# A change to a kernel

A Trainium2 kernel in raw Bass. Each change is traced through the code before it is run; then its result is given, and at the end why.

## The inputs

From the reference program:

~~~python
D_MODEL = 1024
BATCH = 1
SEQ = 512
DEPTH = 1
DEC_BATCH = 8
DEC_SEQ = 1
PAST_LEN = 4096
PAGE_SIZE = 128
HEAD_SIZE = 64
C_RWKV = D_MODEL // 2
N_RWKV_HEADS = C_RWKV // HEAD_SIZE
D_DECAY_LORA = 64
D_ICLR_LORA = 64
D_GATE_LORA = 128
GN_EPS = 64e-5
C_CONV = D_MODEL // 2
CONV_WIDTH = 31
N_MEM = 256
N_XHEADS = 4
XHEAD_DIM = D_MODEL // N_XHEADS
D_FF = -(-8 * D_MODEL // (3 * 256)) * 256
W_RWKV = 3 * C_RWKV + D_DECAY_LORA + D_ICLR_LORA + D_GATE_LORA
W_IN = W_RWKV + 2 * C_CONV + 2 * D_MODEL
NORM_EPS = 1e-6
LN_EPS = 1e-5
kernel_name = "rwkv7_conformer_gated_hybrid_step"
~~~

The reference program's inputs, by name, type and shape:

~~~text
x_prompt: float32 [1, 512, 1024]
x_sample: float32 [8, 1, 1024]
mem_prompt: float32 [1, 256, 1024]
state_rwkv: float32 [1, 8, 8, 64, 64]
state_shift: float32 [1, 8, 1792]
state_conv: float32 [1, 8, 30, 512]
cache_mem_k: float32 [1, 8, 256, 4, 256]
cache_mem_v: float32 [1, 8, 256, 4, 256]
w_in: float32 [1, 1024, 4864]
tshift_mu: float32 [1, 1792]
decay_w0: float32 [1, 512]
decay_w2: float32 [1, 64, 512]
iclr_a0: float32 [1, 512]
iclr_a2: float32 [1, 64, 512]
gate_g2: float32 [1, 128, 512]
k_k: float32 [1, 512]
k_a: float32 [1, 512]
r_k: float32 [1, 8, 64]
lnx_g: float32 [1, 512]
lnx_b: float32 [1, 512]
w_out_rwkv: float32 [1, 512, 1024]
glu_b: float32 [1, 1024]
conv_w: float32 [1, 31, 512]
conv_b: float32 [1, 512]
conv_ln_g: float32 [1, 512]
conv_ln_b: float32 [1, 512]
w_pw: float32 [1, 512, 1024]
b_pw: float32 [1, 1024]
merge_gate_b: float32 [1, 2048]
w_out: float32 [1, 1024, 1024]
g_mix_pre: float32 [1, 1024]
g_mix_post: float32 [1, 1024]
g_mem: float32 [1, 1024]
w_q: float32 [1, 1024, 1024]
w_k: float32 [1, 1024, 1024]
w_v: float32 [1, 1024, 1024]
w_o_x: float32 [1, 1024, 1024]
g_x_pre: float32 [1, 1024]
g_x_post: float32 [1, 1024]
g_ffn_pre: float32 [1, 1024]
g_ffn_post: float32 [1, 1024]
w_gate_up: float32 [1, 1024, 5632]
w_down: float32 [1, 2816, 1024]
~~~

## The kernel

This version passes the check below. Parts that the changes do not touch are left out, as marked.

~~~python
import concourse.bass as bass
from concourse import mybir
F32 = mybir.dt.float32
F32R = mybir.dt.float32r
ALU = mybir.AluOpType
ACT = mybir.ActivationFunctionType
AX = mybir.AxisListType
P = 128
D = 1024
KT = D // P
T = 512
B = 8
# ... lines 13 to 15 left out
NP = C // P
HS = 64
NC = T // HS
W_RWKV = 3 * C + 256
N_SHIFT = W_RWKV // P
# ... lines 21 to 26 stand in the diff
NORM_EPS, LN_EPS, GN_EPS = 1e-6, 1e-5, 64e-5
DECAY = -0.6065306597126334
LN_SCALE = 2.0 ** 30
LN_HALF = 10.397207708399179
VECTORS = [("decay_w0", 4), ("iclr_a0", 4), ("k_k", 4), ("k_a", 4), ("r_k", 4), ("lnx_g", 4), ("lnx_b", 4),
# ... lines 32 to 41 left out
B_O = 86
# ... lines 43 to 46 left out
TOK_S = B + T // 2
TOK = ((slice(0, TOK_S), slice(TOK_S, NT)), (slice(TOK_S, NT), slice(0, TOK_S)), (slice(0, TOK_S), slice(TOK_S, NT)))
TOK_N = ((TOK_S, NT - TOK_S), (NT - TOK_S, TOK_S), (TOK_S, NT - TOK_S))
# ... lines 50 to 86 left out
MIX_AHEAD = 5
# ... lines 88 to 95 left out
def hybrid_step_kernel(nc, A, O):
# ... lines 97 to 99 left out
    q_scratch = nc.dram_tensor("q_scratch", [B, D], F32, kind="Internal").ap()
# ... lines 101 to 125 left out
    h_hi = buf("h_hi", [P, KT, NT], F32R)
    h_lo = buf("h_lo", [P, KT, NT], F32R)
# ... lines 128 to 228 left out
    y_buf = buf("y_buf", [P, KT, NT])
# ... lines 230 to 239 left out
    stat_s = buf("stat_s", [B * XH // 2, 2, 2])
    q_tok = buf("q_tok", [B, D])
    cursor[0] -= 4 * D
    o_rows = buf("o_rows", [P, 2, B // 2 * XHD])
    cursor[0] -= 4 * B // 2 * XHD
    prob_t = buf("prob_t", [P, 2, T])
    assert cursor[0] <= small_base
    cursor[0] = attn_base
    cache = buf("cache", [P, CACHE_SLOTS, D])
    q_bc = buf("q_bc", [P, 2, D])
    cursor[0] = attn_base
    x_tok2 = buf("x_tok2", [P, T // P, D])
    xs_tok2 = buf("xs_tok2", [B, D])
    wy_hi = buf("wy_hi", [P, 2, KT, P], F32R)
    wy_lo = buf("wy_lo", [P, 2, KT, P], F32R)
    assert cursor[0] <= attn_base + 4 * D * 9
# ... lines 256 to 276 left out
    ys_tok = buf("ys_tok", [B, D])
    def y_tok(j):
        return w_raw[:, j].rearrange("p k c -> p (k c)")
    ps = nc.alloc_psum_tensor("ps", [P, 8, 512], F32)
    def sem(name):
        return nc.alloc_semaphore(name)
    w_landed = [sem(f"w_landed{i}") for i in range(RAW_SLOTS)]
    w_hi_ready, w_lo_ready, block_done = sem("w_hi_ready"), sem("w_lo_ready"), sem("block_done")
    out_taken = [sem("out_taken0"), sem("out_taken1")]
# ... lines 286 to 295 left out
    class Norm:
        squares, stats, rsqrt, scaled, hi, lo = (norm_squares, norm_stats, norm_rsqrt, norm_scaled, norm_hi, norm_lo)
# ... lines 298 to 332 left out
    def weights(b):
        if b == B_K:
            return kx_hi[:, :], kx_lo[:, :]
        if B_K < b < B_MIX:
            n = (b - B_K - 1) % 3
            return (sx_hi[:, :], sx_lo[:, :]) if n == 2 else (w_hi[:, n], w_lo[:, n])
        if B_SKEW[0] <= b < B_PLAIN:
            if b < B_O - 2:
                n, slots = (b - B_SKEW[0]) % 6, ((wy_hi, wy_lo), (wx_hi, wx_lo), (w_hi, w_lo))
            elif b < B_O:
                n, slots = b % 2, ((wx_hi, wx_lo),)
            else:
                n, slots = (b - B_O) % 6, ((wx_hi, wx_lo), (w_hi, w_lo), (wz_hi, wz_lo))
            hi, lo = slots[n // 2]
            return hi[:, n % 2], lo[:, n % 2]
        if B_LAST <= b < B_LAST + 4:
            return wh_hi[:, b - B_LAST], wh_lo[:, b - B_LAST]
        return w_hi[:, b % 2], w_lo[:, b % 2]
    def freed(b):
# ... lines 352 to 363 left out
        if B_SKEW[0] <= b < B_PLAIN:
            return b - 5
        if B_LAST <= b < B_LAST + 4:
            return B_DOWN
# ... lines 368 to 373 stand in the diff
    def turned_probs(h):
        if h < XH - 1:
            return prob_t[:, :, :]
        return y_buf[:, 2:4].rearrange("p k n -> p (k n)")[:, 0:2 * T].rearrange("p (m t) -> p m t", m=2)
# ... lines 378 to 380 left out
    def piece(pe, b, h, x_hi, x_lo, ks, x_ready=None, taken=None):
        hi, lo = weights(b)
        t = int(b >= B_O)
        for k in ks:
# ... lines 385 to 390 left out
            for n, (w, x) in enumerate(((hi, x_hi), (hi, x_lo), (lo, x_hi))):
                mm = nc.tensor.matmul(ps[:, 2 * (b % 2) + h, 0:TOK_N[t][h]], w[:, k, :], x[:, k, TOK[t][h]],
                                      start=(k == 0 and n == 0), stop=(k == KT - 1 and n == 2))
        if ks[-1] == KT - 1:
            mm.then_inc(block_done if h else a_done, 1)
    def dense(pe, b, s, x_hi, x_lo, kts=KT, k0=0, x0=0, width=HALF, parts=2, first=True, last=True,
              taken=None, x_ready=None, more=0):
        hi, lo = weights(b)
# ... lines 399 to 401 left out
        for k in range(k0, k0 + kts):
            if x_ready is not None:
                pe.wait_ge(x_ready[0], x_ready[1] + k + 1)
            for n, (w, x) in enumerate(((hi, x_hi), (hi, x_lo), (lo, x_hi))):
# ... lines 406 to 410 left out
        if k0 + kts == block_kts(b):
            mm.then_inc(block_done, 1)
    def wide_rows(slot):
        return slot.rearrange("p k c -> p (k c)").rearrange("p (k c) -> p k c", k=2)
    def dense_values(pe, a, u):
        b = B_V + 4 * a + u
        hi, lo = weights(b)
# ... lines 418 to 420 left out
        for kk in range(2):
            k = 2 * u + kk
            for n, (w, x) in enumerate(((hi, m_hi), (lo, m_hi), (hi, m_lo))):
# ... lines 424 to 426 left out
        mm.then_inc(block_done, 1)
# ... lines 428 to 431 left out
    def split_hi(b, more=0, more4=0):
        nc.scalar.wait_ge(w_landed[b % RAW_SLOTS], 16 * (b // RAW_SLOTS + 1) + 16 * more4)
        if freed(b) is not None:
            nc.scalar.wait_ge(block_done, freed(b) + more)
        kts = block_kts(b)
        nc.scalar.activation(weights(b)[0][:, 0:kts], w_raw[:, b % RAW_SLOTS, 0:kts], ACT.Copy).then_inc(w_hi_ready, 1)
    def square_parts(out, src, first):
        for r in range(2):
            for g in range(4):
                k = 4 * r + g
                nc.tensor.wait_ge(norm_squares, first + k + 1)
                mm = nc.tensor.matmul(out(slice(32 * g, 32 * g + 32)), model_mean[:, 0:32], src(k), start=(r == 0), stop=(r == 1))
        mm.then_inc(norm_stats, 1)
    def keep_parts(n, dst, src):
        nc.scalar.wait_ge(norm_stats, 2 * n - 1)
        nc.scalar.activation(dst, src, ACT.Copy, scale=32.0).then_inc(norm_rsqrt, 1)
    def sum_parts(n, out, src):
        nc.tensor.wait_ge(norm_rsqrt, 2 * n - 1)
        nc.tensor.matmul(out, model_mean[:, :], src, start=True, stop=True).then_inc(norm_stats, 1)
    def log_exp_table():
        nc.scalar.preload_act_table_set("natural_log_exp_and_others")
    def act_rsqrt(norm, out, src, eps_col):
        log_exp_table()
        nc.scalar.wait_ge(norm.stats, 2 * norm.turn + 2)
        link_a(nc.scalar.activation(out, src, ACT.Ln, bias=eps_col))
        nc.scalar.activation(out, out, ACT.Exp, scale=-0.5).then_inc(norm.rsqrt, 1)
    def act_split(norm, src, hi, tiles=KT):
        for k in range(tiles):
            nc.scalar.wait_ge(norm.scaled, norm.tiles + k + 1)
            nc.scalar.activation(hi[:, k], src[:, k], ACT.Copy).then_inc(norm.hi, 1)
    def dve_scale_split(norm, x, scale, gain, tmp, lo, hi, tiles=KT):
        nc.vector.wait_ge(norm.rsqrt, 2 * norm.turn + 2)
        for k in range(tiles + 1):
# ... lines 465 to 467 left out
            if k:
                nc.vector.wait_ge(norm.hi, norm.split + k)
                nc.vector.tensor_tensor(lo[:, k - 1], tmp[:, k - 1], hi[:, k - 1].bitcast(F32), ALU.subtract
                                        ).then_inc(norm.lo, 1)
# ... lines 472 to 478 left out
        return (W_RWKV + C + P * p, W_RWKV + P * p, W_RWKV + 2 * C + 2 * P * p, W_RWKV + 2 * C + 2 * P * p + P,
                P * (p + 1), P * (p + 5), P * (p + 9))[j]
    def weight_view(name):
        return A[name][0].rearrange("(k p) c -> p k c", p=P)
# ... lines 483 to 488 stand in the diff
    f_lo_ready, gn_centred, gn_mean_mm = sem("f_lo_ready"), sem("gn_centred"), sem("gn_mean_mm")
    gn_rsqrt, gn_scaled, gn_squares, gn_var_mm = sem("gn_rsqrt"), sem("gn_scaled"), sem("gn_squares"), sem("gn_var_mm")
    k_tok_ready, k_used, ln_centred, ln_mean = sem("k_tok_ready"), sem("k_used"), sem("ln_centred"), sem("ln_mean")
    ln_rsqrt, ln_squares, ln_var, mem_back = sem("ln_rsqrt"), sem("ln_squares"), sem("ln_var"), sem("mem_back")
    mem_landed, mem_stored, mem_taken, mem_turned = sem("mem_landed"), sem("mem_stored"), sem("mem_taken"), sem("mem_turned")
    merged, mixed_hi, mixed_lo, o_hi = sem("merged"), sem("mixed_hi"), sem("mixed_lo"), sem("o_hi")
    o_lo, o_kept, o_turned, prob_ready = sem("o_lo"), sem("o_kept"), sem("o_turned"), sem("prob_ready")
    prob_s_ready, prob_s_turned, prob_t_ready, prob_turned = sem("prob_s_ready"), sem("prob_s_turned"), sem("prob_t_ready"), sem("prob_turned")
# ... lines 497 to 502 left out
    vec_turned, weighed, win_landed, win_turned = sem("vec_turned"), sem("weighed"), sem("win_landed"), sem("win_turned")
# ... lines 504 to 507 left out
    cache_landed = [sem(f"cache_landed{i}") for i in range(CACHE_SLOTS)]
# ... lines 509 to 516 left out
    with nc.Block() as block:
        @block.sync
        def _(sp):
            def load(b, src, more=0, kts=KT):
                if not (isinstance(b, int) and b < RAW_SLOTS):
                    sp.wait_ge(w_lo_ready, b - RAW_SLOTS + 1 + more)
                sp.dma_start(w_raw[:, b % RAW_SLOTS, 0:kts], src).then_inc(w_landed[b % RAW_SLOTS], 16)
            def load_parameters():
                at = 0
                for name, rows in VECTORS:
                    src = A[name][0]
                    src = src if name == "r_k" else src.rearrange("(r p) -> r p", p=P)
                    src = src.rearrange("(r h) n -> r (h n)", h=2) if name == "r_k" else src
                    sp.dma_start(p_rows[at:at + rows, 1, :], src).then_inc(prm_landed, 16)
# ... lines 531 to 550 left out
            with sp.Fori(0, KT // 4) as i:
                for u in range(4):
                    load(B_GB + u, w_in_v[:, :, bass.ds(i * (4 * P) + (W_RWKV + 2 * C + D + P * u), P)], more=4 * i)
# ... lines 554 to 570 left out
            def load_cache(t):
                name, j = ("cache_mem_k", t) if t < 2 * B else ("cache_mem_v", t - 2 * B)
                if t == 0:
                    sp.wait_ge(x2_turned, 9)
                    sp.wait_ge(mem_stored, 32)
                if t == 9:
# ... lines 577 to 590 stand in the diff
                load_cache(t)
            for m in range(4):
                load(B_O + m, weight_view("w_o_x")[:, :, P * m:P * m + P])
            sp.wait_ge(q_taken, 1)
            sp.dma_start(q_scratch, q_tok[:, :]).then_inc(q_stored, 16)
# ... lines 596 to 601 stand in the diff
                if b == 1:
                    for m in range(4, 6):
                        load(B_O + m, weight_view("w_o_x")[:, :, P * m:P * m + P])
                while t < 4 * B and t - CACHE_SLOTS < 2 * (b - 1):
# ... lines 606 to 612 stand in the diff
            sp.wait_ge(shift_taken, 1)
            sp.dma_start(o_shift_p[0], shift_out[0:1].rearrange("p j n -> p (j n)")).then_inc(state_stored, 16)
            sp.dma_start(o_shift_s[0], shift_out[1:1 + B].rearrange("p j n -> p (j n)")).then_inc(state_stored, 16)
            sp.wait_ge(state_taken, 1)
# ... lines 617 to 638 left out
            for n, (j, d) in enumerate(LAST_ROWS):
                if n % 2 == 0:
                    sp.wait_ge(y_turn_v, 4 + n)
                    cols = slice(D // 2 * d, D // 2 * (d + 1))
# ... lines 643 to 648 left out
        def _(pool):
# ... lines 650 to 653 left out
            for t, v in ((stack_id, 0.0), (head_ones, 1.0), (head_mean, 1.0 / HS),
                         (model_mean, 1.0 / D), (conv_mean, 1.0 / C), (mask_s, 1.0), (mask_t, 1.0)):
                pool.memset(t[:], v).then_inc(consts_made, 1)
            for j, v in enumerate((NORM_EPS, GN_EPS, LN_EPS, LN_HALF)):
# ... lines 658 to 678 left out
            def split_lo(b, more=0):
                pool.wait_ge(w_hi_ready, b + 1 + more)
                kts = block_kts(b)
                hi, lo = weights(b)
                pool.tensor_tensor(lo[:, 0:kts], w_raw[:, b % RAW_SLOTS, 0:kts], hi[:, 0:kts].bitcast(F32),
                                   ALU.subtract).then_inc(w_lo_ready, 1)
            pool.wait_ge(consts_made, N_CONSTS)
            split_lo(0)
            split_lo(1)
            def split_lows(b0, end):
                with pool.Fori(0, (end - b0) // RAW_SLOTS) as i:
                    for u in range(RAW_SLOTS):
                        split_lo(b0 + u, more=RAW_SLOTS * i)
                for b in range(end - (end - b0) % RAW_SLOTS, end):
                    split_lo(b)
            split_lows(2, B_K)
            pool.wait_ge(conv_ready, 1)
            for b in range(B_K, B_K + 3):
                split_lo(b)
            pool.wait_ge(w_lo_ready, B_MIX)
            split_lows(B_MIX, B_OUT)
            split_lo(B_OUT)
            pool.wait_ge(w_lo_ready, B_OUT + 2)
            for b in range(B_OUT + 2, B_O + 3):
                split_lo(b)
            for b in range(B_O + 6, B_UP + 8):
                split_lo(b)
            split_lows(B_UP + 8, B_DOWN - 2)
            for b in range(B_DOWN - 2, N_BLOCKS):
                split_lo(b)
        @block.tensor
        def _(pe):
# ... lines 711 to 732 left out
            def turn_x(h, k):
                if k >= 6:
                    pe.wait_ge(*((n_mix.lo, n_mix.split + k - 5) if h else (x_scaled_v, 2 + k - 5)))
# ... lines 736 to 738 left out
            def first_highs(b, h, x_ready):
                hi = weights(b)[0]
# ... lines 741 to 746 left out
            def first_lows(b, h):
                lo = weights(b)[1]
# ... lines 749 to 752 left out
                mm.then_inc(block_done if h else x_turned, 1)
# ... lines 754 to 799 left out
            def step(p, k):
# ... lines 801 to 883 left out
                elif name == "y":
                    def out(c, h, apart):
                        return ps[fm(h), 5, HS * (c // 2):HS * (c // 2 + 1)] if apart else ps[fm(h), 4, HS * c:HS * (c + 1)]
                    def inner(c, h, m):
                        r, n, apart = rows(h, c % 2, False), c - c % 2 + h, c % 2 != h
# ... lines 889 to 1122 left out
            with pe.Fori(0, KT // 2) as i:
                for u in range(4):
                    b = B_MIX + u
                    dense(pe, b, b % 2, h_hi, h_lo, kts=KT // 2, x0=NP * (u % 2), taken=b // 2 + 2 * i, more=4 * i)
            def half_sum(t, h):
# ... lines 1128 to 1130 left out
                small(ps[:, 6, 0:TOK_N[t][h]], model_mean[:, :], sq_acc[:, TOK[t][h]]).then_inc(post_stats_mm, 1)
            def half_next(t, h):
# ... lines 1133 to 1135 left out
                square_parts(lambda r: ps[r, 7, 0:TOK_N[t][h]], lambda k: y_buf[:, k, TOK[t][h]], KT * (q + 1))
            def half_mean(t, h):
                q = 2 * t + h
                sum_parts(q + 2, ps[:, 7, 0:TOK_N[t][h]], y_buf[:, 0, TOK[t][h]])
# ... lines 1140 to 1155 left out
            def next_a(t, b0, taken):
                for m in range(6):
# ... lines 1158 to 1160 left out
                    if m == 3:
                        piece(pe, b, 0, h_hi, h_lo, range(2), taken=taken(m))
                        half_next(t, 1)
                        piece(pe, b, 0, h_hi, h_lo, range(2, 4))
                        half_mean(t, 1)
                        piece(pe, b, 0, h_hi, h_lo, range(4, KT))
                    else:
                        piece(pe, b, 0, h_hi, h_lo, every, taken=taken(m),
                              x_ready=(norm_lo, KT * (2 * t + 2)) if m == 0 else None)
            def next_b(t, b0):
                for m in range(6):
                    b = b0 + m
                    piece(pe, b, 1, h_hi, h_lo, every, taken=(out_taken[b % 2], b // 2),
                          x_ready=(norm_lo, KT * (2 * t + 3)) if m == 0 else None)
            mixed = (Rows(mx_hi, h_hi), Rows(mx_lo, h_lo))
# ... lines 1176 to 1191 left out
            def query_half(m, ks=range(KT)):
                b = B_Q + m
                piece(pe, b, 1, h_hi, h_lo, ks, taken=(out_taken[b % 2], query_taken(m)),
                      x_ready=(norm_lo, KT * 3) if m == Q_ORDER[0] else None)
            def turn_queries():
                pe.wait_ge(out_taken[0], query_taken(6) + 1)
                pe.wait_ge(out_taken[1], query_taken(7) + 1)
                for k in range(KT):
                    mm = tr(ps[0:B, 6 + k // 4, P * (k % 4):P * (k % 4) + P], y_buf[:, k, 0:B], ident[:, :])
                mm.then_inc(q_turned, 1)
            def scores(h):
# ... lines 1203 to 1206 left out
                for t in range(T // P):
                    for d in range(2):
                        mm = small(ps[:, 4 + 2 * (h % 2) + t // 2, MEM * (t % 2):MEM * (t % 2 + 1)],
                                   y_buf[:, 2 * h + d, B + P * t:B + P * t + P], kt[:, 2 * h + d, :],
                                   start=(d == 0), stop=(d == 1))
                    mm.then_inc(score_mm, 1)
            def turn_probs(h):
                pe.wait_ge(prob_ready, h + 1)
                if h == XH - 1:
                    pe.wait_ge(attn_exp, 4 * XH)
                elif h:
                    pe.wait_ge(prob_t_ready, h)
                for t in range(T // P):
                    for m in range(2):
                        mm = tr(ps[:, (6 if h == XH - 1 else 0) + m, P * t:P * t + P], probs(h)[:, t, P * m:P * m + P], ident[:, :])
                mm.then_inc(prob_turned, 1)
            def weigh(h):
                pe.wait_ge(prob_t_ready, h + 1)
                if h == 1:
                    pe.wait_ge(o_lo, 1)
                if h == 2:
                    pe.wait_ge(attn_exp, 4 * 3)
                for d in range(2):
                    for m in range(2):
                        mm = small(head_banks(h)[:, d], v_tok[:, m, XHD * h + P * d:XHD * h + P * d + P], turned_probs(h)[:, m],
                                   start=(m == 0), stop=(m == 1))
                mm.then_inc(weighed, 1)
            half = B * XH // 2
# ... lines 1235 to 1242 left out
                    mm = tr(ps[:, 7, half * m:half * (m + 1)], prob_s[:, P * m:P * m + P], ident[0:half, 0:half])
                mm.then_inc(prob_s_turned, 1)
            def sample_values(g):
                pe.wait_ge(prob_z_ready, g + 1)
# ... lines 1247 to 1257 stand in the diff
                for b in range(B // 2):
                    for d in range(2):
                        at = XHD * (b % 2) + P * d
                        mm = tr(ps[:, 4 + 2 * g + b // 2, at:at + P], o_rows[:, g, XHD * b + P * d:XHD * b + P * (d + 1)],
# ... lines 1262 to 1265 left out
            for m in range(6, KT):
                b = B_Q + m
                dense(pe, b, b % 2, h_hi, h_lo, taken=query_taken(m))
# ... lines 1269 to 1282 left out
            turn_probs(2)
            turn_probs(3)
            weigh(2)
            weigh(3)
            def o_piece(m, h, ks=every, x_ready=None):
# ... lines 1288 to 1293 stand in the diff
            o_piece(1, 0, ks=range(0, KT - 2))
            pe.wait_ge(o_lo, XH)
            turn_sample_scores(0)
            o_piece(0, 0, ks=range(KT - 2, KT))
            o_piece(1, 0, ks=range(KT - 2, KT))
            o_piece(2, 0)
            turn_sample_probs(0)
            o_piece(3, 0)
            sample_values(0)
            turn_sample_scores(1)
            o_piece(4, 0)
            turn_sample_probs(1)
            o_piece(5, 0, ks=range(0, 3))
            sample_values(1)
# ... lines 1308 to 1315 stand in the diff
            o_piece(1, 1)
            pe.wait_ge(shift_taken, 1)
            for c in range(NP):
                tr(ps[0:TAPS - 1, 4, P * c:P * c + P], glu_last[:, c, :], ident[:, :])
                tr(ps[0:B, 5, P * c:P * c + P], glu_s[:, c, :], ident[:, :])
                mm = tr(ps[0:HS, 6, P * c:P * c + P], s_final[:, c, :], ident[:, :])
            mm.then_inc(state_turned, 1)
            o_piece(6, 0)
            o_piece(7, 0)
            rest_b(1, B_O, lambda: pe.wait_ge(state_taken, 1), h_hi, h_lo)
            next_a(1, B_UP, lambda m: (a_taken, 19 + m) if m < 2 else (up_taken, m // 2) if m % 2 else (a_taken, 20 + m // 2))
            next_b(1, B_UP)
            for b in range(B_UP + 6, B_UP + 8):
                dense(pe, b, b % 2, h_hi, h_lo, taken=b // 2)
            with pe.Fori(0, FT // 2 - 2) as i:
                for u in range(4):
                    b = B_UP + 8 + u
                    dense(pe, b, b % 2, h_hi, h_lo, taken=b // 2 + 2 * i, more=4 * i)
# ... lines 1334 to 1341 left out
            def down_piece(m, j, h):
                b = B_DOWN + 3 * m + j
                hi, lo = weights(b)
# ... lines 1345 to 1348 left out
                for k in range(DOWN_KT[j]):
                    for n, (w, x) in enumerate(((hi, f_hi), (hi, f_lo), (lo, f_hi))):
                        mm = nc.tensor.matmul(ps[:, 2 * (m % 2) + h, 0:TOK_N[2][h]], w[:, k, :], x[:, k0 + k, TOK[2][h]],
                                              start=(j == 0 and k == 0 and n == 0),
                                              stop=(j == 2 and k == DOWN_KT[2] - 1 and n == 2))
                if j == 2:
                    mm.then_inc(block_done if h else a_done, 1)
# ... lines 1356 to 1378 left out
            def turn_branch(k):
                for j in range(2, 4):
                    mm = tr(ps[:, 2 * j + k // 4, P * (k % 4):P * (k % 4) + P], y_buf[:, k, B + P * j:B + P * j + P],
# ... lines 1382 to 1413 left out
        def _(act):
# ... lines 1415 to 1419 left out
            def row_roots(cols):
                link_a(go(x_stat[:, cols], x_stat[:, cols], ACT.Ln, scale=1.0 / D, bias=eps[:, 0:1]))
# ... lines 1422 to 1429 left out
            def scale_rows(t):
                go(x_tok[:, t, D // 2:D], x_tok[:, t, D // 2:D], ACT.Copy, scale=x_stat[:, t:t + 1]).then_inc(x_scaled_a, 1)
            def x_high(h, k):
                act.wait_ge(x_turned, 2 + k if h == 0 else 11 + k if k < 4 else 16 if k == 4 else 13 + k)
                go(h_hi[:, k, 2 * P * h:2 * P * (h + 1)], early_rows(h, k), ACT.Copy, scale=mix_gain[:, k:k + 1]).then_inc(n_mix.hi if h else x_scaled_a, 1)
# ... lines 1435 to 1461 left out
            def tile_out(b, j, tile):
                act.wait_ge(block_done, b + 1)
# ... lines 1464 to 1482 left out
            def gate_out(b, dst, col):
                act.wait_ge(block_done, b + 1)
# ... lines 1485 to 1629 left out
            def key_out(m):
                b = B_K + m
                act.wait_ge(block_done, b + 1)
# ... lines 1633 to 1642 left out
            def value_out(a):
                act.wait_ge(block_done, B_V + 4 * a + 4)
# ... lines 1645 to 1649 left out
            act.wait_ge(n_mem.lo, n_mem.split + KT)
# ... lines 1651 to 1737 left out
            act.wait_ge(block_done, B_OUT)
# ... lines 1739 to 1749 left out
            def branch_piece(t, b, m, h):
                n = piece_no(t, m, h)
                act.wait_ge(*((a_done, 13 + m if t else m - 1) if h == 0 else (block_done, b + 1)))
                if n >= 2:
                    act.wait_ge(post_added, n - 1)
                if h is None:
                    go(two(sq_tmp[:, n % 2]), out_view(b % 2), ACT.Square).then_inc(post_squares, 1)
                    go(two(y_buf[:, m]), out_view(b % 2), ACT.Copy).then_inc(out_taken[b % 2], 1)
                else:
                    go(sq_tmp[:, n % 2, TOK[t][h]], half_view(b, h), ACT.Square).then_inc(post_squares, 1)
                    go(y_buf[:, m, TOK[t][h]], half_view(b, h), ACT.Copy).then_inc(out_taken[b % 2] if h else a_taken, 1)
# ... lines 1761 to 1772 left out
            def next_squares(q, ks):
                for k in ks:
                    act.wait_ge(post_x_ready, KT * q + k + 1)
                    go(y_buf[:, k, TOK[q // 2][q % 2]], x_res[:, k, TOK[q // 2][q % 2]], ACT.Square).then_inc(norm_squares, 1)
            def next_highs(q, ks):
                for k in ks:
                    act.wait_ge(norm_scaled, KT * (q + 1) + k + 1)
                    go(h_hi[:, k, TOK[q // 2][q % 2]], ps[:, 4 + k % 2, 0:TOK_N[q // 2][q % 2]], ACT.Copy).then_inc(norm_hi, 1)
            def query_out(m, h):
                b = B_Q + m
                act.wait_ge(*((a_done, 6 + m + 1) if h == 0 else (block_done, finished(b))))
                if h is None:
                    go(two(y_buf[:, m]), out_view(b % 2), ACT.Copy).then_inc(out_taken[b % 2], 1)
                else:
                    go(y_buf[:, m, TOK[0][h]], half_view(b, h), ACT.Copy).then_inc(out_taken[b % 2] if h else a_taken, 1)
# ... lines 1788 to 1792 left out
            branch_piece(0, B_OUT, 0, None)
            split_hi(B_OUT + 5)
            split_hi(B_OUT + 6)
            branch_piece(0, B_OUT + 1, 1, None)
            split_hi(B_OUT + 7)
            branch_piece(0, B_OUT + 2, 2, 0)
            branch_piece(0, B_OUT + 3, 3, 0)
# ... lines 1800 to 1808 left out
            branch_piece(0, B_OUT + 4, 4, 0)
# ... lines 1810 to 1812 left out
            for m in range(5, KT):
                branch_piece(0, B_OUT + m, m, 0)
            def half_b_beside_norms(t, b0, next_b0):
                half_root(2 * t)
                branch_piece(t, b0 + 2, 2, 1)
# ... lines 1818 to 1820 left out
                branch_piece(t, b0 + 3, 3, 1)
# ... lines 1822 to 1824 left out
                branch_piece(t, b0 + 4, 4, 1)
# ... lines 1826 to 1831 left out
                branch_piece(t, b0 + 5, 5, 1)
# ... lines 1833 to 1835 left out
                branch_piece(t, b0 + 6, 6, 1)
                branch_piece(t, b0 + 7, 7, 1)
# ... lines 1838 to 1856 left out
            def exps(h):
                act.wait_ge(attn_max, h + 1)
                for t in range(T // P):
                    j = 4 * h + t
                    go(probs(h)[:, t], ps[:, 4 + 2 * (h % 2) + t // 2, MEM * (t % 2):MEM * (t % 2 + 1)], ACT.Exp,
                       scale=XHD ** -0.5, bias=stat[:, 0, j:j + 1], accum_out=stat[:, 1, j:j + 1]).then_inc(attn_exp, 1)
            def take_prob_t(h):
                act.wait_ge(prob_turned, h + 1)
                if 0 < h < XH - 1:
                    act.wait_ge(weighed, h)
                go(turned_probs(h), ps[:, 6:8, :] if h == XH - 1 else ps[:, 0:2, :], ACT.Copy).then_inc(prob_t_ready, 1)
            def o_high(h):
                act.wait_ge(weighed, h + 1)
                go(h_hi[:, 2 * h:2 * h + 2, B:NT], head_banks(h), ACT.Copy).then_inc(o_hi, 1)
            def sample_exps(g):
                act.wait_ge(attn_max, XH + g + 1)
                go(prob_s[:, :], ps[0:B * XH // 2, 6, 0:MEM], ACT.Exp, scale=XHD ** -0.5, bias=stat_s[:, g, 0:1],
# ... lines 1874 to 1902 left out
            take_prob_t(2)
            take_prob_t(3)
            o_high(2)
            o_high(3)
# ... lines 1907 to 1914 stand in the diff
            keep_outputs(0)
            sample_exps(1)
            branch_piece(1, B_O + 4, 4, 0)
            keep_outputs(1)
            branch_piece(1, B_O + 5, 5, 0)
# ... lines 1920 to 1923 left out
            ins.then_inc(o_hi, 1)
            branch_piece(1, B_O, 0, 1)
# ... lines 1926 to 1929 left out
            branch_piece(1, B_O + 1, 1, 1)
# ... lines 1931 to 1936 left out
            branch_piece(1, B_O + 6, 6, 0)
            branch_piece(1, B_O + 7, 7, 0)
# ... lines 1939 to 1941 left out
            def gate_piece(j, h):
                b = B_UP + 2 * j
                if h == 0:
# ... lines 1945 to 1947 left out
                    go(silu[:, TOK[1][0]], half_view(b, 0), ACT.Silu).then_inc(a_taken, 1)
                else:
                    if j:
                        act.wait_ge(out_taken[1], B_UP // 2 + j)
                    act.wait_ge(block_done, b + 1)
                    if h:
                        go(silu[:, TOK[1][1]], half_view(b, 1), ACT.Silu).then_inc(out_taken[0], 1)
                    else:
                        go(two(silu[:, :]), out_view(0), ACT.Silu).then_inc(out_taken[0], 1)
            def f_high(j):
                act.wait_ge(out_taken[1], B_UP // 2 + j + 1)
                src = y_buf[:, j] if j < 3 else f_tmp[:, j % 2]
                go(f_hi[:, j], src, ACT.Copy).then_inc(f_hi_ready, 1)
# ... lines 1961 to 1995 left out
            def down_out(m, h):
                n = piece_no(2, m, h)
                s = m % 2
                act.wait_ge(*((a_done, A_DONE + m - KT + 3) if h == 0 else
                              (block_done, B_LAST + m - KT + 3 if h else B_DOWN + 3 * m + 3)))
                act.wait_ge(post_added, n - 1)
                if h is None:
                    act.wait_ge(f_lo_ready, FT)
                    go(two(sq_tmp[:, n % 2]), out_view(s), ACT.Square).then_inc(post_squares, 1)
                    go(two(y_buf[:, m]), out_view(s), ACT.Copy, scale=prm_col("g_ffn_post", m)).then_inc(out_taken[s], 1)
                else:
                    src = ps[:, 2 * s + h, 0:TOK_N[2][h]]
                    go(sq_tmp[:, n % 2, TOK[2][h]], src, ACT.Square).then_inc(post_squares, 1)
                    go(y_buf[:, m, TOK[2][h]], src, ACT.Copy, scale=prm_col("g_ffn_post", m)).then_inc(
# ... lines 2010 to 2039 left out
            for n, (j, d) in enumerate(LAST_ROWS):
# ... lines 2041 to 2045 left out
        def _(dve):
# ... lines 2047 to 2060 left out
            def scale_rows(t):
                ts(x_tok[:, t, 0:D // 2], x_tok[:, t, 0:D // 2], x_stat[:, t:t + 1], None, ALU.mult).then_inc(x_scaled_v, 1)
            def x_low(h, k):
                if h:
                    dve.wait_ge(n_mix.hi, k + 1)
                else:
                    dve.wait_ge(x_scaled_a, 2 + k + 1)
                stt(h_lo[:, k, 2 * P * h:2 * P * (h + 1)], early_rows(h, k), mix_gain[:, k:k + 1],
                    h_hi[:, k, 2 * P * h:2 * P * (h + 1)].bitcast(F32), ALU.mult, ALU.subtract).then_inc(n_mix.lo if h else x_scaled_v, 1)
# ... lines 2070 to 2092 left out
            tt(h_lo[:, :, T:NT], xs_fm[:, :, :], h_hi[:, :, T:NT].bitcast(F32), ALU.subtract).then_inc(cols_taken, 1)
# ... lines 2094 to 2115 left out
            def conv_tap(p, t):
                src, w = glu[:, t:t + T], prm[:, 0, NP * t + p:NP * t + p + 1]
# ... lines 2118 to 2200 left out
            def glu_rows(p):
                b0 = first_block(p)
                dve.wait_ge(block_done, b0 + 2)
# ... lines 2204 to 2294 left out
            def split_lo(b):
                dve.wait_ge(w_hi_ready, b + 1)
                dve.wait_ge(w_lo_ready, b)
                hi, lo = weights(b)
                tt(lo, w_raw[:, b % RAW_SLOTS], hi.bitcast(F32), ALU.subtract).then_inc(w_lo_ready, 1)
# ... lines 2300 to 2304 left out
            def conv_low(c):
                dve.wait_ge(conv_hi, c + 1)
                tt(h_lo[:, c], conv_y[:, c], h_hi[:, c].bitcast(F32), ALU.subtract).then_inc(conv_lo, 1)
            def rwkv_low(j):
                dve.wait_ge(rwkv_hi, j + 1)
                tt(h_lo[:, NP + j], y_fm[:, j], h_hi[:, NP + j].bitcast(F32), ALU.subtract).then_inc(rwkv_lo, 1)
# ... lines 2311 to 2371 left out
            def gated(m):
                taken = B_MIX // 2 + m + 1
                ga, gb = two(gate_a[:, m]), two(gate_b[:, m])
                dve.wait_ge(block_done, B_MIX + 2 * m + 1)
                stt(gb, out_view(0), prm_col("b_pw", m), gb, ALU.add, ALU.mult).then_inc(out_taken[0], 1)
                dve.wait_ge(block_done, B_MIX + 2 * m + 2)
# ... lines 2378 to 2381 left out
            def mixed_low(m, ready):
                dve.wait_ge(mixed_hi, ready)
                hi, lo = (mx_hi, mx_lo) if m < MIX_AHEAD else (h_hi, h_lo)
                tt(lo[:, m, B:NT], gate_b[:, m, 0:T], hi[:, m, B:NT].bitcast(F32), ALU.subtract).then_inc(mixed_lo, 1)
            def mixed_low_s(hi, lo, rows, ready):
                dve.wait_ge(mixed_hi, ready)
                tt(lo[:, rows, 0:B], gate_b[:, rows, T:NT], hi[:, rows, 0:B].bitcast(F32), ALU.subtract).then_inc(mixed_lo, 1)
# ... lines 2389 to 2399 left out
            mixed_low_s(h_hi, h_lo, slice(5, 7), 7)
            mixed_low(5, 8)
            mixed_low(6, 9)
            mixed_low_s(h_hi, h_lo, slice(7, 8), 10)
            mixed_low(7, 11)
            split_lo(B_OUT + 1)
            def piece_add(t, m, h):
                n = piece_no(t, m, h)
                cols = slice(0, NT) if h is None else TOK[t][h]
# ... lines 2409 to 2415 left out
            def half_add(q, ks, gain):
                cols, width = TOK[q // 2][q % 2], TOK_N[q // 2][q % 2]
                if ks[0] == 0:
                    dve.wait_ge(post_rsqrt, q + 1)
                for k0 in ks[::2]:
                    for k in (k0, k0 + 1):
                        if k >= 2:
                            dve.wait_ge(post_x_ready, KT * q + k - 1)
                        if gain is None:
                            ins = tt(ps[:, 4 + k % 2, 0:width], y_buf[:, k, cols], ps[:, 6, 0:width], ALU.mult)
                        else:
                            ins = stt(ps[:, 4 + k % 2, 0:width], y_buf[:, k, cols], prm_col(gain, k), ps[:, 6, 0:width],
# ... lines 2428 to 2433 left out
            def next_split(q, ks, gain):
                cols, width = TOK[q // 2][q % 2], TOK_N[q // 2][q % 2]
# ... lines 2436 to 2438 left out
                for k0 in ks[::2]:
# ... lines 2440 to 2444 left out
                    for k in (k0, k0 + 1):
                        dve.wait_ge(norm_hi, KT * (q + 2) + k + 1)
                        tt(h_lo[:, k, cols], ps[:, 4 + k % 2, 0:width], h_hi[:, k, cols].bitcast(F32),
# ... lines 2448 to 2476 left out
            def head_max(h):
                for t in range(0, T // P, 2):
                    dve.wait_ge(score_mm, 4 * h + t + 2)
                    ins = V.tensor_reduce(stat[:, 0, 4 * h + t:4 * h + t + 2],
                                          ps[:, 4 + 2 * (h % 2) + t // 2, :].rearrange("p (t m) -> p t m", m=MEM),
                                          AX.X, ALU.max, negate=True)
                link_v(ins)
                ts(stat[:, 0, 4 * h:4 * h + 4], stat[:, 0, 4 * h:4 * h + 4], XHD ** -0.5, None, ALU.mult
                   ).then_inc(attn_max, 1)
# ... lines 2486 to 2491 left out
            def o_low(h):
                dve.wait_ge(o_hi, h + 1)
                tt(h_lo[:, 2 * h:2 * h + 2, B:NT], head_banks(h), h_hi[:, 2 * h:2 * h + 2, B:NT].bitcast(F32), ALU.subtract
                   ).then_inc(o_lo, 1)
            def sample_scores(b, ms=range(2)):
                dve.wait_ge(q_landed[b % 2], 16 * (b // 2 + 1))
                for m in ms:
                    t = 2 * b + m
                    dve.wait_ge(cache_landed[t % CACHE_SLOTS], 16 * (t // CACHE_SLOTS + 1))
                    for h in range(XH):
                        keys = cache[:, t % CACHE_SLOTS, XHD * h:XHD * (h + 1)]
                        ins = V.tensor_tensor_reduce(keys, keys, q_bc[:, b % 2, XHD * h:XHD * (h + 1)], 1.0, 0.0,
                                                     ALU.mult, ALU.add, sc[:, m, XH * b + h:XH * b + h + 1])
                    ins.then_inc(k_used, 1)
            half = B * XH // 2
            def sample_max(g):
                dve.wait_ge(sc_turned, g + 1)
                link_v(V.tensor_reduce(stat_s[:, g, 0:1], ps[0:half, 6, 0:MEM], AX.X, ALU.max, negate=True))
                ts(stat_s[:, g, 0:1], stat_s[:, g, 0:1], XHD ** -0.5, None, ALU.mult).then_inc(attn_max, 1)
            def sample_norm(g):
                dve.wait_ge(attn_exp, 4 * XH + g + 1)
# ... lines 2513 to 2518 left out
            head_max(0)
            sample_scores(0)
            head_norm(0)
            sample_scores(1)
            head_max(1)
# ... lines 2524 to 2536 stand in the diff
            sample_scores(5)
            o_low(3)
            split_lo(B_O + 4)
            sample_max(0)
# ... lines 2541 to 2548 left out
            split_lo(B_O + 5)
# ... lines 2550 to 2555 left out
            dve.wait_ge(o_hi, XH + 1)
            turned = ps[:, 4:8, :].rearrange("p n (b d c) -> p (n b) d c", b=2, d=2)
            for d in range(2):
                ins = tt(h_lo[:, d:KT:2, 0:B], turned[:, :, d, ::32].rearrange("p b h -> p h b"),
                         h_hi[:, d:KT:2, 0:B].bitcast(F32), ALU.subtract)
            ins.then_inc(o_lo, 1)
# ... lines 2562 to 2567 left out
            def up_piece(j, h):
# ... lines 2569 to 2572 left out
                else:
                    dve.wait_ge(block_done, b + 1)
                    dve.wait_ge(out_taken[0], B_UP // 2 + j + 1)
                tt(y_buf[:, j, TOK[1][h]], ps[:, 2 + h, 0:TOK_N[1][h]], silu[:, TOK[1][h]], ALU.mult
                   ).then_inc(out_taken[1] if h else up_taken, 1)
            def f_low(j):
                dve.wait_ge(out_taken[1], B_UP // 2 + j + 1)
                dve.wait_ge(f_hi_ready, j + 1)
                tt(f_lo[:, j], y_buf[:, j], f_hi[:, j].bitcast(F32), ALU.subtract).then_inc(f_lo_ready, 1)
# ... lines 2582 to 2591 left out
            def up_block(j, more=0):
                b = B_UP + 2 * j + 1
                dve.wait_ge(block_done, b + 1 + 2 * more)
# ... lines 2595 to 2621 left out
            for n, (j, d) in enumerate(LAST_ROWS):
# ... lines 2623 to 2628 left out
_OUTS = [(1, T, D), (B, 1, D), (1, 1, C // HS, HS, HS), (1, 1, W_RWKV), (1, 1, TAPS - 1, C), (1, 1, MEM, XH, XHD),
         (1, 1, MEM, XH, XHD), (1, B, C // HS, HS, HS), (1, B, W_RWKV), (1, B, TAPS - 1, C)]
def kernel(**inputs):
# ... lines 2632 to 2641 left out
    for i, shape in enumerate(_OUTS):
# ... lines 2643 to 2646 left out
~~~

## The check

Each version is built for the chip and then run in the instruction-level simulator with its race detector on. The run must end, and the outputs must be finite and agree with the reference within bounds. A version can fail by a data race, a semaphore race, a deadlock, NaN or inf, wrong values, a read of memory that it has not written, or a refusal by the build. The simulator fills memory that was never written with NaN and refuses most reads of bytes that still belong to an earlier tile.

## Change 1, to the kernel above

~~~diff
--- before.py
+++ after.py
@@ -21,6 +21,7 @@
 TAPS = 31
 MEM = 256
 CACHE_SLOTS = 11
+APART = (27, 28)
 XH, XHD = 4, D // 4
 FF = 2816
 FT = FF // P
@@ -368,6 +369,12 @@
         if b >= B_LAST + 4:
             return b - 5
         return b - 1
+    def cache_tile(t):
+        if t == APART[0]:
+            return prob_t[:, :, :].rearrange("p m t -> p (m t)")
+        if t == APART[1]:
+            return y_buf[:, 6:8].rearrange("p k n -> p (k n)")[:, 0:D]
+        return cache[:, t % CACHE_SLOTS]
     def probs(h):
         rows = y_buf[:, 2 * h:2 * h + 2].rearrange("p k n -> p (k n)")[:, 0:T // P * MEM]
         return rows.rearrange("p (t m) -> p t m", m=MEM)
@@ -483,6 +490,7 @@
     post_squares, post_added, post_stats_mm = sem("post_squares"), sem("post_added"), sem("post_stats_mm")
     post_rsqrt, post_x_ready = sem("post_rsqrt"), sem("post_x_ready")
     branch_scaled = sem("branch_scaled")
+    apart_landed = sem("apart_landed")
     a_done, a_taken, up_taken = sem("a_done"), sem("a_taken"), sem("up_taken")
     attn_exp, attn_max, conv_hi, conv_lo = sem("attn_exp"), sem("attn_max"), sem("conv_hi"), sem("conv_lo")
     conv_ready, conv_scaled, conv_silu, f_hi_ready = sem("conv_ready"), sem("conv_scaled"), sem("conv_silu"), sem("f_hi_ready")
@@ -577,14 +585,18 @@
                     sp.wait_ge(block_done, B_Q)
                 if t == 5:
                     sp.wait_ge(block_done, finished(B_Q + 1))
-                if t >= CACHE_SLOTS:
+                if t == APART[0]:
+                    sp.wait_ge(weighed, XH - 1)
+                elif t == APART[1]:
+                    sp.wait_ge(prob_turned, XH)
+                elif t >= CACHE_SLOTS:
                     old = t - CACHE_SLOTS
                     if old < 2 * B:
                         sp.wait_ge(k_used, old + 1)
                     else:
                         sp.wait_ge(v_used, old - 2 * B + 1)
                 src = A[name][0][j // 2].rearrange("(m p) h d -> m p (h d)", p=P)[j % 2]
-                sp.dma_start(cache[:, t % CACHE_SLOTS], src).then_inc(cache_landed[t % CACHE_SLOTS], 16)
+                sp.dma_start(cache_tile(t), src).then_inc(apart_landed if t in APART else cache_landed[t % CACHE_SLOTS], 16)
             for m in range(KT):
                 load(B_Q + m, weight_view("w_q")[:, :, P * m:P * m + P])
             for t in (0, 1, 2, 3, 4, 9, 10, 5, 6, 7, 8):
@@ -596,6 +608,9 @@
             sp.wait_ge(q_stored, 16)
             t = CACHE_SLOTS
             for b in range(B):
+                if b == 5:
+                    for apart in APART:
+                        load_cache(apart)
                 if b >= 2:
                     sp.wait_ge(k_used, 2 * (b - 1))
                 sp.dma_start(q_bc[:, b % 2], q_scratch[b].partition_broadcast(P)).then_inc(q_landed[b % 2], 16)
@@ -606,7 +621,8 @@
                     load_cache(t)
                     t += 1
             while t < 4 * B:
-                load_cache(t)
+                if t not in APART:
+                    load_cache(t)
                 t += 1
             for m in range(6, KT):
                 load(B_O + m, weight_view("w_o_x")[:, :, P * m:P * m + P])
@@ -1247,11 +1263,14 @@
                 for b in range(B // 2 * g, B // 2 * (g + 1)):
                     for m in range(2):
                         t = 2 * B + 2 * b + m
-                        pe.wait_ge(cache_landed[t % CACHE_SLOTS], 16 * (t // CACHE_SLOTS + 1))
+                        if t in APART:
+                            pe.wait_ge(apart_landed, 32)
+                        else:
+                            pe.wait_ge(cache_landed[t % CACHE_SLOTS], 16 * (t // CACHE_SLOTS + 1))
                         for h in range(XH):
                             mm = small(ps[32 * h:32 * h + 1, 4 + b // 2, XHD * (b % 2):XHD * (b % 2 + 1)],
                                        prob_c[:, m, XH * b + h:XH * b + h + 1],
-                                       cache[:, t % CACHE_SLOTS, XHD * h:XHD * (h + 1)], start=(m == 0), stop=(m == 1))
+                                       cache_tile(t)[:, XHD * h:XHD * (h + 1)], start=(m == 0), stop=(m == 1))
                         mm.then_inc(v_used, 1)
             def turn_outputs(g):
                 pe.wait_ge(o_kept, g + 1)
@@ -1288,6 +1307,17 @@
                 b = B_O + m
                 taken = (out_taken[b % 2], b // 2) if h else (a_taken, 11 + m) if m >= 2 else None
                 piece(pe, b, h, h_hi, h_lo, ks, taken=taken)
+            def first_o_piece():
+                hi, lo = weights(B_O)
+                out = ps[:, 2 * (B_O % 2) + 1, 0:TOK_N[1][1]]
+                pe.wait_ge(out_taken[B_O % 2], B_O // 2)
+                for k in range(KT):
+                    for n, w in enumerate((hi, lo)):
+                        nc.tensor.matmul(out, w[:, k, :], h_hi[:, k, TOK[1][1]], start=(k == 0 and n == 0), stop=False)
+                pe.wait_ge(o_lo, XH + 1)
+                for k in range(KT):
+                    mm = nc.tensor.matmul(out, hi[:, k, :], h_lo[:, k, TOK[1][1]], start=False, stop=(k == KT - 1))
+                mm.then_inc(block_done, 1)
             for h in range(XH - 1):
                 pe.wait_ge(o_lo, h + 1)
                 o_piece(0, 0, ks=range(2 * h, 2 * h + 2))
@@ -1308,8 +1338,8 @@
             turn_outputs(0)
             o_piece(5, 0, ks=range(3, KT))
             turn_outputs(1)
-            pe.wait_ge(o_lo, XH + 1)
-            o_piece(0, 1)
+            pe.wait_ge(o_hi, XH + 1)
+            first_o_piece()
             for j in range(N_SHIFT):
                 mm = tr(ps[0:1 + B, 4 + j // 4, P * (j % 4):P * (j % 4) + P], p_last[:, j, :], ident[:, :])
             mm.then_inc(state_turned, 1)
@@ -1907,8 +1937,8 @@
             act.wait_ge(mem_stored, 32)
             split_hi(B_O + 4)
             split_hi(B_O + 5)
+            branch_piece(1, B_O, 0, 0)
             sample_exps(0)
-            branch_piece(1, B_O, 0, 0)
             branch_piece(1, B_O + 1, 1, 0)
             branch_piece(1, B_O + 2, 2, 0)
             branch_piece(1, B_O + 3, 3, 0)
@@ -2524,13 +2554,13 @@
             sample_scores(2)
             head_norm(1)
             head_max(2)
-            split_lo(B_O + 3)
             o_low(0)
+            head_max(3)
             head_norm(2)
-            head_max(3)
             sample_scores(3, (0,))
             head_norm(3)
             o_low(1)
+            split_lo(B_O + 3)
             sample_scores(3, (1,))
             sample_scores(4)
             o_low(2)
~~~

### Trace

1. Hunks, in order.
- `APART = (27, 28)`: a constant.
- `cache_tile(t)`: tile 27 goes to `prob_t`, tile 28 to the first 1024 floats of `y_buf[:, 6:8]`, the rest to `cache[:, t % 11]`.
- New semaphore `apart_landed`.
- `load_cache`: new waits `weighed >= 3` and `prob_turned >= 4`, new destination and semaphore.
- SP loop: both apart tiles are issued at `b == 5`; the tail loop skips them.
- `sample_values`: `apart_landed >= 32` and `cache_tile(t)`.
- `first_o_piece`: replaces `o_piece(0, 1)`, bank 1, waits `o_hi >= 5` and then `o_lo >= 5`.
- ACT: `branch_piece(1, B_O, 0, 0)` before `sample_exps(0)`.
- DVE: `head_max(3)` before `head_norm(2)`; `split_lo(B_O + 3)` after `o_low(1)`.

2. Is every tile loaded once? The inner loop loads while `t - 11 < 2 * (b - 1)`: b=1 none, b=2 loads 11 and 12, b=7 ends with t=23. Neither 27 nor 28 is met there. The tail runs 23 to 31 and skips the two. All 32 tiles are covered.

3. Do the slot counts still match? Slot 5 held 5, 16, 27 and slot 6 held 6, 17, 28. The skipped loads were the last of both slots, since 38 and 39 do not exist. Tile 29 sits in slot 7 after 7 and 18, and its wait of 16*(29//11+1)=48 is met by three loads. Tiles 30 and 31 follow in the same way.

4. `apart_landed`: two DMAs share it. The Trainium skill's DMA page warns that intermediate counts with two transfers in flight say nothing. The reader waits for 32, the full sum of both, so both have landed. Tile 27 is b=5, m=1 and tile 28 is b=6, m=0; each is read only behind that wait.

5. Is `prob_t` free at `weighed >= 3`? `turned_probs(h)` is `prob_t` for h=0,1,2 and `y_buf[:, 2:4]` for h=3. The last writer is `take_prob_t(2)`, the last reader `weigh(2)`, whose final matmul makes the third increment. It is free, and no later `take_prob_t` touches it.

6. What else lies on those bytes? `o_rows` is 2*1024*4=8192 bytes and the cursor then goes back 4*8//2*256=4096, so `prob_t` (2*512*4=4096 bytes) is exactly `o_rows[:, 1]`. Could `keep_outputs` overwrite tile 27? Its body is left out. Group 1 copies what `sample_values(1)` made, and b=4 and 5 share bank 6. A copy after both ends the reads of tile 27. Group 0 belongs in `o_rows[:, 0]`, over `q_tok`, which is not `prob_t`. No printed line contradicts this.

7. Is `y_buf[:, 6:8]` free at `prob_turned >= 4`? Its last users are `scores(3)`, `exps(3)`, `head_norm(3)` and then `turn_probs(3)`, which waits `prob_ready >= 4` and `attn_exp >= 16`. The fourth increment follows its last transpose. Next writers are `branch_piece(1, B_O + 6, 6, 0)` and m=7, waiting `a_done >= 19` and 20. Those come from `o_piece(6, 0)` and `(7, 0)`, issued on PE after `sample_values(1)`, and the Trainium skill's TensorE page says matmuls complete in program order. Pieces 0 to 5 write only `y_buf[:, 0:6]`. The view is 1024 of 2*520 floats, contiguous; `prob_t` flattens to 1024. Both are F32 like `cache`, so the matmul operands stay legal.

8. Does SP at `b == 5` close a cycle? SP holds back `q_bc` for b=5 until `weigh(2)` and `turn_probs(3)` finish. These need `head_norm(3)` on DVE, which sits after `sample_scores(3, (0,))`. That needs q for b=3 and tile 6, both issued earlier. `sample_scores(4)` uses q for b=4 (needs `k_used >= 6`) and tiles 8 and 9. DVE's first need of b=5 is `sample_scores(5)`, after `o_low(2)`. `weigh(2)` also needs `take_prob_t(2)`, behind `turn_probs(2)`, `head_norm(2)` and `weighed >= 2`; none of them needs q for b=5. The weights for O blocks 0 to 5 are loaded by b=1. No cycle.

9. SP tail: 23 to 26 wait `k_used` 13 to 16. 29, 30 and 31 wait `v_used` 3, 4 and 5, all from `sample_values(0)`, which uses tiles 16 to 23 and only needs the front of the tail. Loads of O blocks 6 and 7 follow and are first used at `o_piece(6, 0)`, after `sample_values(1)`.

10. DVE move of `head_max(3)`: it needs `score_mm >= 16`. Does `scores(3)` need `head_norm(2)`? The first consumer of `prob_ready >= 3` is `turn_probs(2)`, printed after the left-out stretch; the placement and waits of `scores(3)` are not printed. `weigh(1)` may precede it and needs `o_lo >= 1`, which `o_low(0)` gives before `head_max(3)`. `attn_max` order stays 0,1,2,3. The maxima write `stat[:, 0, 12:16]` only.

11. `split_lo(B_O + 3)` later: who waits for `w_lo_ready = B_O + 4`? SP's b=1 load of block B_O+5 waits `B_O + 6 - RAW_SLOTS`. `RAW_SLOTS` is left out. With 2 the old order would already have hung, as that split stood behind `sample_scores(2)`, whose q follows those loads. So it is at least 3 and the wait is at most B_O+3, met by Pool. PE first needs the block at `o_piece(3, 0)`, after `o_lo >= 4`; the split is before `o_low(2)`. Order with the B_O+4 split holds. Pool's next split, B_O+6, needs its high half, whose slot awaits the block five back, well after these DVE splits.

12. ACT swap: `branch_piece(1, B_O, 0, 0)` waits `a_done >= 13`. PE gives it at the end of `o_piece(0, 0)`, after `turn_sample_scores(0)` and before `turn_sample_probs(0)`, so it does not need `sample_exps(0)`. `post_added >= n - 1` concerns pieces of the earlier branch. DVE may wait for `sample_exps(0)`, but this piece asks nothing later of DVE. Writes go to `y_buf[:, 0]`, dead since `turn_probs(0)`. The read is bank 0; PE next writes bank 2, then `o_piece(2, 0)` waits `a_taken`.

13. `first_o_piece`: `B_O % 2` = 0, so bank 1, width 264, columns 0:264 of `h_hi`, including the eight sample columns. `o_hi >= 5` follows ACT's sample write; the other columns are covered by the earlier `o_lo >= 4`. Sum: hi·h_hi + lo·h_hi + hi·h_lo, the same three products. `start` is set once, `stop` once, and nothing else opens a group in bank 1 between. The weights were awaited by `o_piece(0, 0)`; `out_taken[0] >= 43` is kept.

14. Does earlier PE work collide with DVE's read of banks 4:8 for the sample low half? Before `o_lo >= 5` only bank 1 is written. Transposes into bank 4 come after that wait. `block_done` gets one increment, as before.

15. Weighing: all the printed waits close. The riskiest access is tile 27 on `prob_t`/`o_rows[:, 1]`, released by `sp.wait_ge(weighed, XH - 1)` and read behind `pe.wait_ge(apart_landed, 32)`; tile 28 is next. Residual doubt lies in the unseen `keep_outputs`, `scores` waits and PE order. The forecast is a pass.

Verdict before the run: it passes the check (chance of passing: 84 in 100).

### Result

The version passed the check. It also gave the right result on a Trainium2 chip.

## Why change 1 passed

A near version deadlocked:

~~~text
DeadlockException: Deadlock detected!
simulate(): machine quiescent with 18 timeline(s) still parked — deadlock:
  core 0 I-10140: parked on SemWait { wait: SyncWait { sync_type: semaphore, id: 203, ant_name: Some("prob_turned"), wait_mode: sem_ge_imm, wait_value: Some(4), wait_reg: None }, receive_overhead_ns: 8 }
  core 0 I-12057: parked on SemWait { wait: SyncWait { sync_type: semaphore, id: 255, ant_name: Some("q_landed1"), wait_mode: sem_ge_imm, wait_value: Some(32), wait_reg: None }, receive_overhead_ns: 11 }
[cut]
~~~

From that version to this one:

~~~diff
--- before.py
+++ after.py
@@ -609,5 +609,5 @@
             t = CACHE_SLOTS
             for b in range(B):
-                if b == 3:
+                if b == 5:
                     for apart in APART:
                         load_cache(apart)
~~~

The easiest place to break was the position of the apart loads in SP's loop. SP works in order, so `sp.wait_ge(weighed, XH - 1)` for tile 27 holds back every later `q_bc` load.

PE issues `turn_probs(3)` before `weigh(2)`, so the third `weighed` needs `prob_ready` 4. That comes from `head_norm(3)`, which DVE issues after `sample_scores(3, (0,))`. This call waits for `q_landed[1]` at 16*(3//2+1)=32, the b=3 load.

With `if b == 5:` the loads for b=3 and b=4 are already issued. DVE first needs b=5 at `sample_scores(5)`, after `head_norm(3)` and `o_low(2)`, so the chain ends.

With `if b == 3:` it closes on itself. The message shows I-12057 parked on `q_landed1` >= 32, which is DVE's wait. I-10140, on `prob_turned` >= 4, is likely ACT in `take_prob_t(3)`: SP would stop first at `weighed` >= 3, since `weigh(2)` stands behind `turn_probs(3)`. SP's own entry is not among the lines shown.

The rule, that an in-order queue must not place a wait before the load which that wait's producers need, follows from the code, and the message agrees.

The trace in hindsight. The forecast was right. Step 8 decided it: it follows SP's hold to `head_norm(3)` behind `sample_scores(3, (0,))` and finds q for b=3 and b=4 issued earlier. It lists what the hold needs but does not say that `weigh(2)` queues behind `turn_probs(3)`, which ties even the tile 27 wait to `head_norm(3)`. One detail is false: step 11 says that the slot of B_O+6 awaits the block five back. `weights` reuses six slots from `B_O`, and `freed(b)` returns `b - 5` as a count of `block_done`, which is reached when block b-6, here B_O, has finished. That block ends in `first_o_piece`, well after the DVE splits, so the step's conclusion stands. Steps 6 (`keep_outputs`), 10 (placement of `scores(3)`), 12 (the `post_added` count) and 13 (the weight waits in `piece`) rested partly on left-out lines. The pass settles these doubts for the simulator, and the right result on the chip agrees.

To carry over. When a load with new waits is put into an in-order issuing loop, trace each wait back through the producing engines' issue order and check that none needs a load the loop issues later.
